# Two-layer conditioned transformer with pooling mixer, causal attention and squared-ReLU MLPs

A Trainium2 kernel in Tile, and a series of changes to it. Each change is traced through the code, then its result is given.

The kernel keeps `x` transposed in SBUF, channels on partitions and 256 tokens along the free axis, and runs layer 0 (window pooling and an MLP) and then layer 1 (attention with a relative bias and an MLP). Weights stream by DMA in the order of `LOADS`, those of `w_pool` into "al" tiles and the rest through five "raw" slots, and `split_hi` on the scalar engine and `split_lo` on the vector engine turn each half chunk of `w_all` into a high and a low float32r tile. The tensor engine accumulates the products in the eight PSUM banks of tag "ps", and the scalar and vector engines evacuate them. `next_tile` counts weight tiles and fires the callbacks stored by `later`, so norms, modulation and evacuation interleave with the matmuls. The framework draws every semaphore from the tracked reads and writes and gives each tile a slot of its tag at its first write.

## The inputs

The reference program's inputs, by name, type and shape:

~~~text
x: float32 [1, 256, 1024]
c: float32 [1, 1024]
rel_bias: float32 [32, 16]
w_mod: float32 [2, 1024, 6144]
b_mod: float32 [2, 6144]
norm_mix: float32 [2, 1024]
norm_mlp: float32 [2, 1024]
w_pool: float32 [1, 4, 256, 256]
pool_scale: float32 [1, 1024]
w_qkv: float32 [1, 1024, 3072]
w_o: float32 [1, 1024, 1024]
w_up: float32 [2, 1024, 4096]
w_down: float32 [2, 4096, 1024]
norm_final: float32 [1024]
~~~

## The kernel

This version passes the check below.

~~~python
from collections import deque
from contextlib import ExitStack
import concourse.bass as bass
import concourse.tile as tile
from concourse import mybir
from concourse._compat import with_exitstack
F32 = mybir.dt.float32
F32R = mybir.dt.float32r
AF = mybir.ActivationFunctionType
ALU = mybir.AluOpType
AX = mybir.AxisListType
PSUM = bass.MemoryType.PSUM
P = 128
S = 256
D = 1024
KD = D // P
FF = 4 * D
KF = FF // P
H = 16
DH = 64
NP = H // 2
WINDOWS = (2, 4, 8, 16)
PAD = 8
EPS = 1e-6
NBUCKET = 32
REV = P - 1 + S
MASKED = -1e30
TPC = 16
HALF = TPC // 2
LO = S + 2
V_BMOD = 0
V_NMIX = V_BMOD + 2 * 6 * KD
V_NMLP = V_NMIX + 2 * KD
V_PSC = V_NMLP + 2 * KD
V_NF = V_PSC + KD
V_C = V_NF + KD
V_RC = V_C + KD
V_ID = V_RC + 4 * 16
V_PICK = V_ID + P
V_ALL = V_PICK + 32
GROUPS = (3, 2, 1, 0)
PAIRS = {f"sh{j}": ((0, 1, j), (0, 0, j)) for j in range(4)}
PAIRS |= {"g32": ((0, 2, 3), (0, 2, 2)), "g10": ((0, 2, 1), (0, 2, 0))}
PAIRS |= {f"mlp{j}": ((0, 4, j), (0, 3, j)) for j in range(1)}
PAIRS |= {f"shift{j}": ((0, 3, j),) for j in (1, 2)}
BY_VECTOR = {"g10", "shift1", "shift2"}
G_UP0, G_UP1, G_QKV, G_WO = 14, 4, 4, 5
def k_major_first(ns, kt, g):
    return [(n, k) for k in range(kt) for n in ns[:g]] + [(n, k) for n in ns[g:] for k in range(kt)]
UP_ORDER = [k_major_first(list(range(KF)), KD, g) for g in (G_UP0, G_UP1)]
DN_ORDER = k_major_first(list(range(KD)), KF, 0)
QKV_SEQ = [(0, 0), (0, 1)]
for _p in range(1, NP):
    QKV_SEQ += [(_p, 0), (_p, 1), (_p - 1, 2)]
QKV_SEQ += [(NP - 1, 2)]
QKV_ORDER = k_major_first([3 * p + j for p, j in QKV_SEQ], KD, G_QKV)
WO_ORDER = k_major_first(list(range(KD)), KD, G_WO)
UP_STEPS = KF * KD // HALF
DN_STEPS = UP_STEPS
QKV_STEPS = 3 * NP * KD // HALF
WO_STEPS = KD * KD // HALF
STEP_DN0 = UP_STEPS
STEP_QKV = STEP_DN0 + DN_STEPS
STEP_WO = STEP_QKV + QKV_STEPS
STEP_UP1 = STEP_WO + WO_STEPS
STEP_DN1 = STEP_UP1 + UP_STEPS
N_STEPS = STEP_DN1 + DN_STEPS
def spread(first, last, n):
    return [first + (last - first) * i // n for i in range(n)]
LATE_MODS = [(0, 5, 0), (1, 1, 0), (0, 5, 1), (1, 1, 1), (0, 5, 2), (1, 1, 2), (0, 5, 3), (1, 1, 3)]
LATE_MODS += [(1, m, j) for m in (0, 2, 4, 3, 5) for j in range(4)]
LATE_STEPS = (
    spread(17, STEP_DN0, 4)
    + spread(STEP_DN0, STEP_QKV - 2, 12)
    + spread(STEP_QKV + 7, STEP_WO - 1, 8)
    + spread(STEP_DN1 - 4, STEP_DN1 + 18, 4)
)
AHEAD = 3
PAIR_GAP = 8
N2_AT, N3_AT = 16, 18
RAW_BUFS = 5
HEAD_STEPS = 12
def load_order():
    order = []
    def pair(name):
        order.extend(("c", name, i) for i in range(2))
    for j in GROUPS:
        pair(f"sh{j}")
        order.append(("p", j))
    pair("g32")
    pair("g10")
    pair("mlp0")
    order.extend([("w0a",), ("w0b",), ("w", 1)])
    order.extend([("m", 0, 4, 1), ("c", "shift1", 0), ("w", 2), ("w", 3), ("m", 0, 4, 2), ("c", "shift2", 0)])
    order.extend([("w", 4), ("m", 0, 4, 3), ("m", 0, 3, 3), ("w", 5)])
    late = 0
    for h in range(HEAD_STEPS - AHEAD, N_STEPS):
        while late < len(LATE_STEPS) and LATE_STEPS[late] <= h:
            order.append(("m",) + LATE_MODS[late])
            late += 1
        if (h + AHEAD) % 2 == 0 and h + AHEAD < N_STEPS:
            order.append(("w", (h + AHEAD) // 2))
    return order
LOADS = load_order()
@with_exitstack
def tile_hybrid_pool_moba(
    ctx: ExitStack,
    tc: tile.TileContext,
    xT: bass.AP,
    c: bass.AP,
    small: bass.AP,
    rel_bias: bass.AP,
    w_mod: bass.AP,
    w_pool: bass.AP,
    w_all: bass.AP,
    onehot: bass.AP,
    out: bass.AP,
):
    nc = tc.nc
    const = ctx.enter_context(tc.tile_pool(name="const", bufs=1))
    raw_p = ctx.enter_context(tc.tile_pool(name="raw", bufs=RAW_BUFS))
    split_p = ctx.enter_context(tc.tile_pool(name="split", bufs=AHEAD + 1))
    xp = ctx.enter_context(tc.tile_pool(name="xp", bufs=1))
    act = ctx.enter_context(tc.tile_pool(name="act", bufs=1))
    tmp = ctx.enter_context(tc.tile_pool(name="tmp", bufs=2))
    dram = ctx.enter_context(tc.tile_pool(name="dram", bufs=1, space=bass.MemoryType.DRAM))
    ps = ctx.enter_context(tc.tile_pool(name="ps", bufs=8, space=PSUM))
    ctx.enter_context(tc.manual_schedule())
    def bank(name):
        return ps.tile([P, 512], F32, tag="ps", name=name)
    def al_tile(shape, name, dt=F32):
        return act.tile(shape, dt, tag="al", bufs=KF, name=name)
    def hl_tile(name):
        return act.tile([P, 2 * S + 4], F32R, tag="hl", bufs=KD, name=name)
    loaded = {}
    n_issued = [0]
    def raw_tile(name):
        return raw_p.tile([P, TPC * P], F32, tag="raw", name="raw_" + name)
    def issue():
        i = n_issued[0]
        if i == len(LOADS):
            return
        n_issued[0] += 1
        key = LOADS[i]
        half = HALF * P
        if key[0] == "p":
            t = al_tile([P, 4 * P], f"wp{key[1]}")
            nc.sync.dma_start(t, w_pool[0][:, key[1] * 4 * P : (key[1] + 1) * 4 * P])
        elif key[0] == "w0a":
            t = loaded["w", 0] = raw_tile("w_0")
            nc.sync.dma_start(t[:, :half], w_all[0][:, :half])
        elif key[0] == "w0b":
            t = loaded["w", 0]
            nc.sync.dma_start(t[:, half:], w_all[0][:, half:])
        else:
            if key[0] == "c":
                layer, m, j = PAIRS[key[1]][key[2]]
                src = w_mod[layer, m * 4 + j]
            else:
                src = w_mod[key[1], key[2] * 4 + key[3]] if key[0] == "m" else w_all[key[1]]
            t = raw_tile("_".join(str(a) for a in key))
            nc.sync.dma_start(t, src)
        loaded[key] = t
        if n_issued[0] < len(LOADS) and LOADS[n_issued[0]][0] in ("p", "w0b"):
            issue()
    vec = const.tile([P, V_ALL], F32, name="vec")
    nc.sync.dma_start(vec, small)
    x = xp.tile([P, KD, S], F32, name="x")
    xs = [x[:, k] for k in range(KD)]
    nc.scalar.dma_start(x, xT.rearrange("p (a b) -> p a b", a=KD))
    for _ in range(RAW_BUFS):
        issue()
    ident = vec[:, V_ID : V_ID + P]
    pick = vec[:, V_PICK : V_PICK + 32]
    rc = vec[:, V_RC : V_RC + 64].rearrange("p (a b) -> p a b", a=4)
    ones = const.tile([P, 1], F32, name="ones")
    nc.vector.memset(ones, 1.0)
    epsc = const.tile([P, 1], F32, name="epsc")
    nc.vector.memset(epsc, EPS)
    warm = const.tile([P, 1], F32, name="warm")
    nc.scalar.activation(warm, ones, AF.Silu)
    ccol = const.tile([P, KD], F32, name="ccol")
    nc.scalar.activation(ccol, vec[:, V_C : V_C + KD], AF.Silu)
    nc.scalar.activation(warm, ones, AF.Sqrt)
    cact = const.tile([P, D], F32, name="cact")
    rb = const.tile([NBUCKET, H], F32, name="rb")
    nc.gpsimd.dma_start(rb, rel_bias)
    oh = const.tile([NBUCKET, S], F32, name="oh")
    nc.gpsimd.dma_start(oh, onehot)
    brow = const.tile([H, REV], F32, name="brow")
    nc.gpsimd.memset(brow[:, : P - 1], MASKED)
    ready = deque()
    def split_hi(h, between=None):
        raw = loaded["w", h // 2][:, h % 2 * HALF * P : (h % 2 + 1) * HALF * P]
        hi = split_p.tile([P, HALF * P], F32R, tag="whi", name=f"w{h}_hi")
        if between is None:
            nc.scalar.copy(hi, raw)
        else:
            a = HALF // 2 * P
            nc.scalar.copy(hi[:, :a], raw[:, :a])
            between()
            nc.scalar.copy(hi[:, a:], raw[:, a:])
        return raw, hi
    def split_lo(h, raw, hi):
        lo = split_p.tile([P, HALF * P], F32R, tag="wlo", name=f"w{h}_lo")
        nc.vector.tensor_sub(lo, raw, hi.bitcast(F32))
        if h % 2 == 1:
            issue()
        ready.extend((hi[:, t * P : (t + 1) * P], lo[:, t * P : (t + 1) * P]) for t in range(HALF))
    def split(h):
        if h < N_STEPS:
            split_lo(h, *split_hi(h))
    def mm_wide(b, w, hl, start, stop):
        hi, lo = w
        nc.tensor.matmul(b, hi, hl[:, : 2 * S], start=start, stop=False)
        nc.tensor.matmul(b[:, S:], lo, hl[:, :S], start=False, stop=stop)
    def mm_sum(dst, w, xh, xl, start, stop):
        hi, lo = w
        nc.tensor.matmul(dst, hi, xh, start=start, stop=False)
        nc.tensor.matmul(dst[:, :S], hi, xl, start=False, stop=False)
        nc.tensor.matmul(dst, lo, xh, start=False, stop=stop)
    def mm_sums(todo):
        for i in range(3):
            for dst, w, xh, xl, start, stop in todo:
                nc.tensor.matmul(
                    dst, w[i // 2], xl if i == 1 else xh, start=start and i == 0, stop=stop and i == 2
                )
    mods = {(i, m): const.tile([P, KD], F32, name=f"mod{i}_{m}") for i in range(2) for m in range(6)}
    known = set()
    def mod_bias(layer, m, j):
        b0 = V_BMOD + (layer * 6 + m) * KD + 2 * j
        return vec[:, b0 : b0 + 2]
    def mod_dve(key, a):
        layer, m, j = key
        raw = loaded[("m",) + key].rearrange("p (a b) -> p a b", a=2)
        dst = mods[layer, m][:, 2 * j : 2 * j + 2]
        nc.vector.scalar_tensor_tensor(
            raw[:, a], raw[:, a], 1.0, cact, op0=ALU.mult, op1=ALU.mult, accum_out=dst[:, a : a + 1]
        )
        if a == 1:
            nc.vector.tensor_add(dst, dst, mod_bias(*key))
            known.add(key)
            issue()
    def pair_mm(name, i, region):
        whole = name in BY_VECTOR
        nk = KD if whole else KD // 2
        w = loaded["c", name, i].rearrange("p (k q n) -> p k q n", k=nk, q=4)
        cols = slice(0, 64) if whole else slice(0, P)
        for k in range(nk):
            c0 = k if whole else i * nk + k
            for q in range(4):
                nc.tensor.matmul(
                    region[32 * q : 32 * q + 32, cols], ccol[:, c0 : c0 + 1].to_broadcast([P, 32]), w[:, k, q],
                    start=c0 == 0, stop=c0 == KD - 1, skip_group_check=True,
                )
        issue()
    def pair_out(name, i, region, tiles=(0, 1)):
        key = PAIRS[name][i]
        layer, m, j = key
        base = 0 if name in BY_VECTOR else 64 * i
        for a in tiles:
            t = tmp.tile([P, 32], F32, tag="pk", bufs=4, name="pk")
            nc.vector.scalar_tensor_tensor(
                t, region[:, base + a * 32 : base + (a + 1) * 32], mod_bias(*key)[:, a : a + 1], pick,
                op0=ALU.add, op1=ALU.mult, accum_out=mods[layer, m][:, 2 * j + a : 2 * j + a + 1],
            )
        known.add(key)
    def mod(*key):
        for a in range(2):
            mod_dve(key, a)
            yield
    junk = [bank("junk")]
    fill = act.tile([P, 2, S], F32, tag="T", bufs=NP, name="fill")[:, 0]
    nc.vector.memset(fill, 1.0)
    def keep_warm(n):
        for _ in range(n):
            nc.tensor.matmul(junk[0][:, :S], fill[:, :P], fill, start=True, stop=True)
    def weave(*streams):
        streams = list(streams)
        while streams:
            for g in list(streams):
                try:
                    next(g)
                except StopIteration:
                    streams.remove(g)
    def gain(layer, m, v0, g, j0=0, j1=KD):
        assert all((layer, m, j) in known for j in range(j0 // 2, j1 // 2))
        v = v0 + layer * KD
        nc.vector.scalar_tensor_tensor(
            g[:, j0:j1], mods[layer, m][:, j0:j1], 1.0, vec[:, v + j0 : v + j1], op0=ALU.add, op1=ALU.mult
        )
    def modv(layer, m, k=None):
        assert all((layer, m, j) in known for j in (range(4) if k is None else (k // 2,))), (layer, m)
        return mods[layer, m]
    class Rms:
        def __init__(self, name):
            self.name = name
            self.bank = None
            self.sq = {}
            self.acc = None
        def square(self, k):
            if k == 0:
                t = self.acc = xp.tile([P, S], F32, tag="ssq", bufs=1, name=f"{self.name}_acc")
            else:
                t = self.sq[k] = tmp.tile([P, S], F32, tag="sq", bufs=3, name=f"{self.name}_sq{k}")
            nc.scalar.activation(t, xs[k], AF.Square)
        def fold(self, k):
            if k > 0:
                nc.vector.tensor_add(self.acc, self.acc, self.sq.pop(k))
        def sums(self, sq, stop):
            first = self.bank is None
            if first:
                self.bank = bank(f"{self.name}_rms")
            for t in range(2):
                nc.tensor.matmul(
                    self.bank[:, t : t + 1], sq[:, t * P : (t + 1) * P], ones, start=first and t == 0, stop=stop,
                    skip_group_check=True,
                )
        def total(self):
            return self.bank[:, :2]
        def rstd(self):
            n = self.name
            total = self.total()
            s = tmp.tile([P, 2], F32, tag="s", name=f"{n}_s")
            nc.scalar.activation(s, total, AF.Sqrt, scale=1.0 / D, bias=epsc)
            v = tmp.tile([P, 2], F32, tag="v", name=f"{n}_v")
            nc.vector.tensor_scalar(v, total, -0.5 / D, -0.5 * EPS, op0=ALU.mult, op1=ALU.add)
            y = tmp.tile([P, 2], F32, tag="y", name=f"{n}_y")
            nc.vector.reciprocal(y, s)
            q = tmp.tile([P, 2], F32, tag="q", name=f"{n}_q")
            nc.vector.tensor_mul(q, y, y)
            nc.vector.tensor_mul(q, q, v)
            self.r = tmp.tile([P, 2], F32, tag="r", name=f"{n}_r")
            nc.vector.scalar_tensor_tensor(self.r, q, 1.5, y, op0=ALU.add, op1=ALU.mult)
        def spread(self):
            for t in range(2):
                nc.tensor.matmul(
                    self.bank[:, S + t * P : S + (t + 1) * P], self.r[:, t : t + 1].to_broadcast([P, P]), ident,
                    start=True, stop=True,
                )
            return self.bank[:, S : 2 * S]
        def to_sbuf(self):
            R = tmp.tile([P, S], F32, tag="R", name=f"{self.name}_R")
            nc.scalar.copy(R, self.bank[:, S : 2 * S])
            return R
    class WideRms(Rms):
        def sums(self, sq, stop):
            first = self.bank is None
            if first:
                self.bank = bank(f"{self.name}_rms")
            nc.tensor.matmul(self.bank[:, :S], fill[:, :P], sq, start=first, stop=stop)
        def total(self):
            own = tmp.tile([P, 2], F32, tag="own", name=f"{self.name}_own")
            for t in range(2):
                d = tmp.tile([P, S], F32, tag="sq", bufs=3, name=f"{self.name}_d{t}")
                nc.vector.scalar_tensor_tensor(
                    d[:, :P], self.bank[:, t * P : (t + 1) * P], 1.0, ident, op0=ALU.mult, op1=ALU.mult,
                    accum_out=own[:, t : t + 1],
                )
            return own
    def scaled(k, R, name):
        t = al_tile([P, S], f"{name}_xr{k}")
        nc.vector.tensor_mul(t, xs[k], R)
        return t
    def unnormed(name, k, gs):
        t = hl_tile(f"{name}_raw{k}")
        nc.scalar.activation(t[:, :S], xs[k], AF.Copy, scale=gs[:, k : k + 1])
        nc.vector.scalar_tensor_tensor(
            t[:, LO : LO + S], xs[k], gs[:, k : k + 1], t[:, :S].bitcast(F32), op0=ALU.mult, op1=ALU.subtract
        )
        return t
    def shift_columns(t, k, sh):
        nc.scalar.copy(t[:, S : S + 1], sh[:, k : k + 1])
        nc.vector.tensor_sub(t[:, S + 1 : LO], sh[:, k : k + 1], t[:, S : S + 1].bitcast(F32))
    def unnormed_out(b, R, name):
        u = tmp.tile([P, S], F32, tag="u", bufs=5, name=f"{name}_u")
        nc.vector.tensor_mul(u, b[:, :S], R)
        e = tmp.tile([P, 1], F32, tag="b", bufs=4, name=f"{name}_b")
        nc.vector.tensor_reduce(e, b[:, S:LO], axis=AX.X, op=ALU.add)
        return u, e
    def residual(b, k, gate):
        t = tmp.tile([P, S], F32, tag="rt", name="rt")
        nc.scalar.activation(t, b[:, S:], AF.Copy, scale=gate[:, k : k + 1])
        nc.vector.tensor_add(t, t, xs[k])
        nc.vector.scalar_tensor_tensor(xs[k], b[:, :S], gate[:, k : k + 1], t, op0=ALU.mult, op1=ALU.add)
    def residual_sum(src, k, gate):
        nc.vector.scalar_tensor_tensor(xs[k], src, gate[:, k : k + 1], xs[k], op0=ALU.mult, op1=ALU.add)
    rms = Rms("n0")
    sq = [al_tile([P, 2, S], f"n0_sq{i}") for i in range(4)]
    keep_warm(13)
    for i in range(4):
        nc.scalar.activation(sq[i], x[:, 2 * i : 2 * i + 2], AF.Square)
    pms = [bank("pma"), bank("pmb")]
    region = {}
    for i, name in enumerate(["sh3", "sh2", "sh1", "sh0", "g32", ("g10", 0), ("g10", 1), "mlp0"]):
        region[name] = pms[i % 2][:, i // 2 * P : (i // 2 + 1) * P]
    nc.vector.tensor_add(sq[0], sq[0], sq[1])
    nc.vector.tensor_add(sq[2], sq[2], sq[3])
    pair_mm("sh3", 0, region["sh3"])
    for i in (0, 2):
        for a in range(2):
            rms.sums(sq[i][:, a], (i, a) == (2, 1))
    gs = const.tile([P, KD], F32, name="gs0_1")
    def pad_tile(name, clear):
        t = al_tile([P, 2, PAD + S], name)
        if clear:
            nc.gpsimd.memset(t[:, :, :PAD], 0.0)
        return t
    pads = [pad_tile(f"ph{g}", True) for g in range(4)]
    pd = [None] * 4
    def mixer(g):
        w = WINDOWS[g]
        gain(0, 1, V_NMIX, gs, 2 * g, 2 * g + 2)
        sh = mods[0, 0]
        h = pads[g]
        for a in range(2):
            k = 2 * g + a
            nc.scalar.activation(
                h[:, a, PAD:], xr[g][:, a], AF.Identity, bias=sh[:, k : k + 1], scale=gs[:, k : k + 1]
            )
        yield
        cur, step = h, 1
        while step < w:
            nxt = pad_tile(f"win{g}_{step}", 2 * step < w)
            nc.vector.tensor_add(nxt[:, :, PAD:], cur[:, :, PAD:], cur[:, :, PAD - step : PAD + S - step])
            yield
            cur, step = nxt, 2 * step
        pd[g] = al_tile([P, 2, S], f"pd{g}")
        nc.vector.scalar_tensor_tensor(
            pd[g], cur[:, :, PAD:], 1.0 / w, h[:, :, PAD:], op0=ALU.mult, op1=ALU.subtract
        )
        e = tmp.tile([P, 2, 16], F32, tag="pe", name=f"pe{g}")
        nc.vector.tensor_mul(
            e[:, :, : w - 1], cur[:, :, PAD : PAD + w - 1], rc[:, g : g + 1, : w - 1].to_broadcast([P, 2, w - 1])
        )
        nc.vector.tensor_sub(pd[g][:, :, : w - 1], e[:, :, : w - 1], h[:, :, PAD : PAD + w - 1])
    pools = {}
    def pool_products(g):
        b = pools[g] = bank(f"pool{g}")
        wp = loaded["p", g].rearrange("p (t n) -> p t n", t=4)
        for n in range(2):
            for k in range(2):
                nc.tensor.matmul(
                    b[:, n * S : (n + 1) * S], wp[:, 2 * n + k], pd[g][:, k], start=k == 0, stop=k == 1
                )
    g1 = const.tile([P, KD], F32, name="g1p")
    n1 = WideRms("n1")
    sq1 = {}
    def pool_out(g):
        cols = slice(2 * g, 2 * g + 2)
        nc.vector.tensor_mul(g1[:, cols], mods[0, 2][:, cols], vec[:, V_PSC + 2 * g : V_PSC + 2 * g + 2])
        for n in (1, 0):
            residual_sum(pools[g][:, n * S : (n + 1) * S], 2 * g + n, g1)
            sq1[2 * g + n] = al_tile([P, S], f"n1_sq{2 * g + n}")
            nc.scalar.activation(sq1[2 * g + n], xs[2 * g + n], AF.Square)
    def pool_sum(k):
        n1.sums(sq1[k], k == 0)
    def take(name, half):
        pair_mm(name, half, region.get((name, half)) or region[name])
    def given(name, i, tiles=(0, 1)):
        pair_out(name, i, region.get((name, i)) or region[name], tiles)
    def both_given(name):
        for i in range(2):
            given(name, i)
    rms.rstd()
    take("sh3", 1)
    both_given("sh3")
    R = rms.spread().rearrange("p (a b) -> p a b", a=1).to_broadcast([P, 2, S])
    cb = [bank(f"cb{i}") for i in range(2)]
    for k in range(KD):
        i, a = divmod(k, KD // 2)
        nc.tensor.matmul(
            cb[i][:, a * P : (a + 1) * P], ccol[:, k : k + 1].to_broadcast([P, P]), ident, start=True, stop=True
        )
    xr = [None] * 4
    def normed(g):
        xr[g] = al_tile([P, 2, S], f"n0_xr{g}")
        nc.vector.tensor_mul(xr[g], x[:, 2 * g : 2 * g + 2], R)
    normed(3)
    m = [mixer(g) for g in range(4)]
    next(m[3])
    for g in (2, 1, 0):
        normed(g)
    for i in range(2):
        nc.scalar.copy(cact[:, i * D // 2 : (i + 1) * D // 2], cb[i])
    take("sh2", 0)
    keep_warm(3)
    take("sh2", 1)
    keep_warm(3)
    for _ in range(4):
        next(m[3])
    both_given("sh2")
    next(m[2])
    weave(m[3])
    take("sh1", 0)
    pool_products(3)
    take("sh1", 1)
    weave(m[2])
    both_given("sh1")
    next(m[1])
    pool_products(2)
    take("sh0", 0)
    keep_warm(2)
    take("sh0", 1)
    weave(m[1])
    both_given("sh0")
    next(m[0])
    pool_products(1)
    take("g32", 0)
    keep_warm(2)
    weave(m[0])
    take("g32", 1)
    pool_products(0)
    both_given("g32")
    pool_out(3)
    pool_out(2)
    take("g10", 0)
    for k in (7, 6, 5):
        pool_sum(k)
    given("g10", 0)
    pool_out(1)
    take("g10", 1)
    given("g10", 1)
    pool_out(0)
    pool_sum(4)
    pool_sum(3)
    pool_sum(2)
    pool_sum(1)
    pool_sum(0)
    take("mlp0", 0)
    n1.rstd()
    keep_warm(1)
    take("mlp0", 1)
    R1 = n1.spread()
    gs01 = const.tile([P, KD], F32, name="gs0_4")
    junk[0] = bank("junk2")
    keep_warm(2)
    hl = [None] * KD
    class Input:
        def __init__(self, j):
            self.ks = (2 * j, 2 * j + 1)
            self.u = {}
        def gain(self):
            gain(0, 4, V_NMLP, gs01, self.ks[0], self.ks[1] + 1)
        def scaled(self, R, a=None):
            for k in self.ks if a is None else self.ks[a : a + 1]:
                self.u[k] = tmp.tile([P, S], F32, tag="h", bufs=2, name=f"h01_u{k}")
                nc.vector.scalar_tensor_tensor(self.u[k], xs[k], gs01[:, k : k + 1], R, op0=ALU.mult, op1=ALU.mult)
        def high(self, a=None):
            sh = modv(0, 3, self.ks[0])
            for k in self.ks if a is None else self.ks[a : a + 1]:
                hl[k] = hl_tile(f"h01_{k}")
                nc.scalar.activation(hl[k][:, :S], self.u[k], AF.Identity, bias=sh[:, k : k + 1])
        def low(self, k):
            nc.vector.scalar_tensor_tensor(
                hl[k][:, S : 2 * S], self.u[k], modv(0, 3, k)[:, k : k + 1], hl[k][:, :S].bitcast(F32),
                op0=ALU.add, op1=ALU.subtract,
            )
        def all(self, R):
            self.gain()
            self.scaled(R)
            self.high()
            for k in self.ks:
                self.low(k)
    now = [0]
    due = {}
    late = [0]
    def later(d, fn):
        due.setdefault(now[0] + d, []).append(fn)
    def late_mods(h):
        while late[0] < 2 * len(LATE_STEPS) and LATE_STEPS[late[0] // 2] + late[0] % 2 <= h:
            mod_dve(LATE_MODS[late[0] // 2], late[0] % 2)
            late[0] += 1
    def next_tile():
        t = now[0]
        todo = due.pop(t, [])
        while todo:
            for fn in todo:
                fn()
            todo = due.pop(t, [])
        if t % HALF == 0:
            h = t // HALF
            if h >= HEAD_STEPS - AHEAD:
                late_mods(h)
                split(h + AHEAD)
        now[0] += 1
        return ready.popleft()
    def up(layer, hl, R):
        name = f"m{layer}u"
        g = (G_UP0, G_UP1)[layer]
        al = [None] * KF
        banks = {}
        first_tiles = []
        def done(n):
            nm = f"{name}{n}"
            def join():
                b = None
                if R is None:
                    u = tmp.tile([P, S], F32, tag="u", bufs=5, name=f"{nm}_u")
                    nc.scalar.activation(u, banks[n][:, :S], AF.Relu)
                else:
                    u, b = unnormed_out(banks[n], R[0], nm)
                later(1, lambda: square(u, b))
            def square(u, b):
                if R is not None:
                    nc.scalar.activation(u, u, AF.Relu, bias=b)
                if n < g:
                    nc.vector.tensor_mul(u, u, u)
                else:
                    nc.scalar.activation(u, u, AF.Square)
                high(n, u)
            def join_pair():
                u = act.tile([P, 2, S], F32, tag="T", bufs=NP, name=f"{nm}_u")
                nc.scalar.activation(u, banks[n].rearrange("p (a b) -> p a b", a=2), AF.Relu)
                later(1, lambda: square_pair(u))
            def square_pair(u):
                nc.vector.tensor_mul(u, u, u)
                later(3, lambda: high(n - 1, u[:, 0]))
                later(7, lambda: high(n, u[:, 1]))
            def high(n, u):
                t = al_tile([P, 2 * S], f"{name}{n}_al", F32R)
                nc.scalar.copy(t[:, :S], u)
                later(HALF - 1, lambda: low(n, u, t))
            def low(n, u, t):
                nc.vector.tensor_sub(t[:, S:], u, t[:, :S].bitcast(F32))
                al[n] = t
            if n >= g:
                later(0, join)
            elif R is not None:
                later(HALF * n, join)
            elif n % 2 == 1:
                later(PAIR_GAP * (n // 2), join_pair)
        for n, k in UP_ORDER[layer]:
            w = next_tile()
            paired = R is None and n < g and n % 2 == 1
            if k == 0:
                banks[n] = banks[n - 1] if paired else bank(f"{name}{n}")
            t = hl[k]
            if R is None:
                a = S if paired else 0
                last = n % 2 == 1 or n >= g
                args = (banks[n][:, a : a + S], w, t[:, :S], t[:, S : 2 * S], k == 0 and a == 0, k == KD - 1 and last)
                if k == 0 and n < HALF:
                    first_tiles.append(args)
                    if n == HALF - 1:
                        mm_sums(first_tiles)
                else:
                    mm_sum(*args)
            else:
                mm_sum(banks[n][:, :LO], w, t[:, :LO], t[:, LO : LO + S], k == 0, k == KD - 1)
            if k == KD - 1:
                done(n)
        return al
    def matmul_out(banks, n, k, w, t, last_k, wide):
        if wide and n < KD - 1:
            mm_wide(banks[n], w, t, k == 0, k == last_k)
        else:
            mm_sum(banks[n][:, :S], w, t[:, :S], t[:, S:], k == 0, k == last_k)
    def tile_out(banks, n, gate, rms, after, wide, wait=0):
        if n < KD - 1:
            def res():
                if wide:
                    residual(banks[n], n, gate())
                else:
                    residual_sum(banks[n][:, :S], n, gate())
                later(2, lambda: (rms.square(n), after(n)))
                later(4, lambda: rms.fold(n))
            later(wait, res)
        else:
            residual_sum(banks[n][:, :S], n, gate())
            after(n)
            rms.square(n)
    def down(layer, al, rms, after):
        name = f"m{layer}d"
        banks = {}
        for n, k in DN_ORDER:
            w = next_tile()
            if k == 0:
                banks[n] = bank(f"{name}{n}")
            matmul_out(banks, n, k, w, al[k], KF - 1, True)
            if k == KF - 1:
                tile_out(banks, n, lambda n=n: modv(layer, 5, n), rms, after, True)
    def norm_tail(rms, R, at):
        later(at, lambda: (rms.sums(rms.acc, False), rms.sums(rms.sq.pop(KD - 1), True)))
        later(at + 1, rms.rstd)
        def keep():
            rms.spread()
            R[0] = rms.to_sbuf()
        later(at + 10, keep)
    def head(d, *fns):
        def run():
            for fn in fns:
                fn()
        later(d, run)
    def mods_of(m, j):
        return lambda: weave(mod(0, m, j))
    def splits(*hs):
        return lambda: [split(h) for h in hs]
    def take_late(name, half):
        def run():
            if name not in region:
                region[name] = bank("pmc")[:, :P]
            take(name, half)
        return run
    def inputs(j):
        return lambda: Input(j).all(R1)
    first = Input(0)
    for a in range(2):
        given("mlp0", 0, (a,))
        given("mlp0", 1, (a,))
        gain(0, 4, V_NMLP, gs01, a, a + 1)
        first.scaled(R1, a)
    w0 = split_hi(0, lambda: first.high(0))
    first.high(1)
    first.low(0)
    split_lo(0, *w0)
    first.low(1)
    R1 = n1.to_sbuf()
    split(1)
    head(2, splits(2))
    head(6, splits(3))
    head(7, mods_of(4, 1))
    head(14, take_late("shift1", 0), lambda: given("shift1", 0), inputs(1))
    head(18, splits(4))
    head(24, splits(5))
    head(28, splits(6))
    head(33, splits(7))
    head(36, mods_of(4, 2))
    head(43, take_late("shift2", 0), lambda: given("shift2", 0), inputs(2))
    head(44, splits(8))
    head(49, splits(9), mods_of(4, 3))
    head(57, mods_of(3, 3), splits(10), inputs(3))
    head(66, splits(11))
    T = []
    def bias_row():
        pb = bank("pb")
        nc.tensor.matmul(pb[:H, :S], rb, oh, start=True, stop=True)
        nc.vector.tensor_copy(brow[:, P - 1 :], pb[:H, :S])
        bd = dram.tile([H, REV], F32, name="bd")
        nc.gpsimd.dma_start(bd, brow)
        def window(p):
            t = act.tile([P, 2, S], F32, tag="T", bufs=NP, name=f"T{p}")
            nc.sync.dma_start(
                t, bass.AP(tensor=bd.tensor, offset=bd.offset + 2 * p * REV, ap=[[1, P], [REV, 2], [1, S]])
            )
            T.append(t)
        for p in range(NP):
            later(8 + 12 * p, lambda p=p: window(p))
    later(225, bias_row)
    al = up(0, hl, None)
    raws = [None] * KD
    gs10 = const.tile([P, KD], F32, name="gs1_1")
    def before_qkv(n):
        if n % 2 == 0:
            gain(1, 1, V_NMIX, gs10, n, n + 2)
        raws[n] = unnormed("h10", n, gs10)
        for k in range(n if n > KD - 3 else 0 if n == KD - 3 else KD, n + 1):
            shift_columns(raws[k], k, modv(1, 0))
    rms = Rms("n2")
    down(0, al, rms, before_qkv)
    R = [None]
    norm_tail(rms, R, N2_AT)
    class Pair:
        def __init__(self, p):
            self.p = p
            self.qk = None
            self.mx, self.sm, self.rs, self.PT, self.v = {}, {}, {}, {}, None
        def dst(self, j):
            p = self.p
            if self.qk is None:
                self.qk = al_tile([P, 2, S], f"qk{p}")
            if j == 2:
                self.vT = tmp.tile([P, S], F32, tag="vT", name=f"vT{p}")
                return self.vT[:, ::-1]
            return self.qk[:, 0] if j == 0 else self.qk[:, 1, ::-1]
        def done(self, j, b):
            u, e = unnormed_out(b, R[0], f"qkv{self.p}_{j}")
            later(1, lambda: nc.scalar.activation(self.dst(j), u, AF.Identity, bias=e))
            if j == 1:
                later(10, self.scores)
            if j == 2:
                later(9, self.values)
        def scores(self):
            p = self.p
            self.sc = [bank(f"sc{p}_{e}") for e in range(2)]
            for t in range(2):
                n = (t + 1) * P
                for e in range(2):
                    rows = slice(e * DH, (e + 1) * DH)
                    nc.tensor.matmul(
                        self.sc[e][:, t * P : t * P + n], self.qk[rows, 0, t * P : (t + 1) * P],
                        self.qk[rows, 1, S - n :], start=True, stop=True,
                    )
            self.prob = [al_tile([P, 2, (t + 1) * P], f"L{p}_{t}") for t in range(2)]
            for i, (t, e) in enumerate(((0, 0), (0, 1), (1, 0), (1, 1))):
                later(2 + i, lambda t=t, e=e: self.logits(t, e))
                later(10 + i, lambda t=t, e=e: self.exp(t, e))
                later(16 + i, lambda t=t, e=e: self.normalize(t, e))
            later(25, lambda: self.transposes(0))
            later(26, lambda: self.transposes(1))
        def logits(self, t, e):
            n = (t + 1) * P
            L = self.prob[t]
            nc.vector.scalar_tensor_tensor(
                L[:, e], self.sc[e][:, t * P : t * P + n], DH**-0.5, T[self.p][:, e, :n], op0=ALU.mult, op1=ALU.add
            )
            if e == 1:
                self.mx[t] = tmp.tile([P, 2], F32, tag="mx", bufs=4, name=f"mx{self.p}_{t}")
                nc.vector.tensor_reduce(self.mx[t], L, axis=AX.X, op=ALU.max, negate=True)
        def exp(self, t, e):
            L = self.prob[t]
            if e == 0:
                self.sm[t] = tmp.tile([P, 2], F32, tag="sm", bufs=4, name=f"sm{self.p}_{t}")
            nc.scalar.activation(
                L[:, e], L[:, e], AF.Exp, bias=self.mx[t][:, e : e + 1], accum_out=self.sm[t][:, e : e + 1]
            )
            if e == 1:
                self.rs[t] = tmp.tile([P, 2], F32, tag="rs", bufs=4, name=f"rs{self.p}_{t}")
                nc.vector.reciprocal(self.rs[t], self.sm[t])
            if self.p == NP - 1 and t + e == 2:
                nc.scalar.activation(warm, ones, AF.Sqrt)
        def normalize(self, t, e):
            L = self.prob[t][:, e]
            nc.scalar.activation(L, L, AF.Copy, scale=self.rs[t][:, e : e + 1])
        def transposes(self, e):
            p = self.p
            pt = bank(f"pt{p}_{e}")
            for i, src in enumerate((self.prob[0][:, e, :], self.prob[1][:, e, P:], self.prob[1][:, e, :P])):
                nc.tensor.transpose(pt[:, i * P : (i + 1) * P], src, ident)
            PT = al_tile([P, 3 * P], f"PT{p}_{e}")
            later(1, lambda: nc.scalar.copy(PT, pt[:, : 3 * P]))
            self.PT[e] = PT
            self.have()
        def values(self):
            p = self.p
            pv = bank(f"pv{p}")
            for t in range(2):
                nc.tensor.transpose(pv[:, t * P : (t + 1) * P], self.vT[:, t * P : (t + 1) * P], ident)
            self.v = tmp.tile([P, 2, P], F32, tag="v2", name=f"v{p}")
            later(1, lambda: nc.scalar.copy(self.v.rearrange("p a b -> p (a b)"), pv[:, :S]))
            self.have()
        def have(self):
            if self.v is not None and len(self.PT) == 2:
                later(9 if self.p < NP - 1 else 5, self.outputs)
        def outputs(self):
            p = self.p
            po = bank(f"po{p}")
            for e in range(2):
                cols = slice(e * DH, (e + 1) * DH)
                nc.tensor.matmul(po[cols, :S], self.v[:, 1, cols], self.PT[e][:, :S], start=True, stop=False)
                nc.tensor.matmul(po[cols, P:S], self.v[:, 0, cols], self.PT[e][:, S:], start=False, stop=True)
            def split_o():
                o = al_tile([P, 2 * S], f"ol{p}", F32R)
                nc.scalar.copy(o[:, :S], po[:, :S])
                def low():
                    nc.vector.tensor_sub(o[:, S:], po[:, :S], o[:, :S].bitcast(F32))
                    ol[p] = o
                later(1, low)
            later(2, split_o)
    ol = [None] * NP
    pairs = [Pair(p) for p in range(NP)]
    banks = {}
    for i, (n, k) in enumerate(QKV_ORDER):
        w = next_tile()
        p, j = divmod(n, 3)
        if k == 0:
            banks[n] = bank(f"qkv{p}_{j}")
        t = raws[k]
        mm_sum(banks[n][:, :LO], w, t[:, :LO], t[:, LO : LO + S], k == 0, k == KD - 1)
        if k == KD - 1:
            later(4 * (i % G_QKV) if i < G_QKV * KD else 0, lambda p=p, j=j, b=banks[n]: pairs[p].done(j, b))
    raws = [None] * KD
    gs11 = const.tile([P, KD], F32, name="gs1_4")
    def before_mlp1(n):
        if n == 0:
            gain(1, 4, V_NMLP, gs11)
        raws[n] = unnormed("h11", n, gs11)
        shift_columns(raws[n], n, modv(1, 3))
    rms = Rms("n3")
    banks = {}
    for n, k in WO_ORDER:
        w = next_tile()
        if k == 0:
            banks[n] = bank(f"wo{n}")
        matmul_out(banks, n, k, w, ol[k], KD - 1, False)
        if k == KD - 1:
            tile_out(banks, n, lambda: modv(1, 2), rms, before_mlp1, False, 3 * n if n < G_WO else 0)
    R = [None]
    norm_tail(rms, R, N3_AT)
    al = up(1, raws, R)
    rms = Rms("nf")
    zs = [act.tile([P, 2, S], F32, tag="T", bufs=NP, name=f"z{i}") for i in range(KD // 2)]
    def gained(k):
        nc.scalar.activation(
            zs[k // 2][:, k % 2], xs[k], AF.Copy, scale=vec[:, V_NF + k : V_NF + k + 1]
        )
    down(1, al, rms, lambda n: gained(n) if n < KD - 1 else None)
    zT = [[bank(f"zT{t}_{i}") for i in range(2)] for t in range(2)]
    def turned(k):
        for t in range(2):
            a = k % 4 * P
            nc.tensor.transpose(zT[t][k // 4][:, a : a + P], zs[k // 2][:, k % 2, t * P : (t + 1) * P], ident)
    rms.sums(rms.acc, False)
    for k in range(KD // 2):
        turned(k)
    rms.sums(rms.sq.pop(KD - 1), True)
    gained(KD - 1)
    for k in range(KD // 2, KD):
        turned(k)
    rms.rstd()
    for i in range(2):
        for t in range(2):
            y = al_tile([P, D // 2], f"y{t}_{i}")
            r = rms.r[:, t : t + 1]
            if t == 0:
                nc.vector.tensor_scalar_mul(y, zT[t][i], r)
            else:
                nc.scalar.activation(y, zT[t][i], AF.Copy, scale=r)
            nc.sync.dma_start(out[t * P : (t + 1) * P, i * D // 2 : (i + 1) * D // 2], y)
def kernel(x, c, rel_bias, w_mod, b_mod, norm_mix, norm_mlp, w_pool, pool_scale,
           w_qkv, w_o, w_up, w_down, norm_final):
    import numpy as np
    import concourse.bacc as bacc
    from concourse.bass_utils import run_bass_kernel_spmd
    asf = lambda a: np.ascontiguousarray(np.asarray(a))
    def cols(v):
        v = asf(v).reshape(-1, P)
        return v.T
    def chunks(t):
        n = t.shape[0] // TPC
        return asf(t.reshape(n, TPC, P, P).transpose(0, 2, 1, 3).reshape(n, P, TPC * P))
    def tiles(w):
        kt, nt = w.shape[0] // P, w.shape[1] // P
        return w.reshape(kt, P, nt, P).transpose(2, 0, 1, 3)
    x, w_mod, w_pool, w_qkv, w_o, w_up, w_down = (
        asf(a) for a in (x, w_mod, w_pool, w_qkv, w_o, w_up, w_down)
    )
    by_row = w_mod.transpose(0, 2, 1).reshape(2, 24, 2, P, D).transpose(0, 1, 3, 2, 4).reshape(2, 24, P, 2 * D)
    wm = asf(by_row)
    for name, keys in PAIRS.items():
        both = np.concatenate([w_mod[i][:, m * D + 2 * j * P : m * D + 2 * (j + 1) * P] for i, m, j in keys], axis=1)
        if name in BY_VECTOR:
            both = both.reshape(KD, P, -1, 2, 4, 32).transpose(2, 1, 0, 4, 3, 5).reshape(-1, P, 2 * D)
        else:
            both = both.reshape(2, KD // 2, P, 4, 4, 32).transpose(0, 2, 1, 4, 3, 5).reshape(2, P, 2 * D)
        for half, (i, m, j) in enumerate(keys):
            wm[i, 4 * m + j] = both[half]
    wp = np.concatenate([tiles(w_pool[0, g]).reshape(-1, P, P) for g in range(4)])
    def ordered(w, order):
        t = tiles(w)
        return chunks(np.stack([t[n, k] for n, k in order]))
    wqkv = w_qkv[0].reshape(D, 3, NP, P).transpose(0, 2, 1, 3).reshape(D, 3 * D)
    w_all = np.concatenate(
        [ordered(w_up[0], UP_ORDER[0]), ordered(w_down[0], DN_ORDER), ordered(wqkv, QKV_ORDER),
         ordered(w_o[0], WO_ORDER), ordered(w_up[1], UP_ORDER[1]), ordered(w_down[1], DN_ORDER)]
    )
    dist = np.arange(S)
    edges = [int(np.ceil(2.0 ** (4 + 3 * j / 8) - 1e-9)) for j in range(16)]
    bucket = np.array([d if d < 16 else 15 + sum(d >= e for e in edges) for d in dist])
    onehot = (bucket[None, :] == np.arange(NBUCKET)[:, None]).astype(np.float32)
    rcount = np.zeros((P, 4, 16), np.float32)
    for g, w in enumerate(WINDOWS):
        rcount[:, g, :] = 1.0 / np.minimum(np.arange(16) + 1, w).astype(np.float32)
    small = np.concatenate(
        [cols(b_mod), cols(norm_mix), cols(norm_mlp), cols(pool_scale), cols(norm_final), cols(c),
         rcount.reshape(P, 64), np.eye(P, dtype=np.float32),
         np.tile(np.eye(32, dtype=np.float32), (4, 1))],
        axis=1,
    )
    arrays = {
        "xT": asf(x[0].T.reshape(KD, P, S).transpose(1, 0, 2).reshape(P, KD * S)),
        "c": asf(c),
        "small": asf(small),
        "rel_bias": asf(rel_bias),
        "w_mod": wm,
        "w_pool": chunks(wp),
        "w_all": w_all,
        "onehot": onehot,
    }
    nc = bacc.Bacc("TRN2", target_bir_lowering=False, num_devices=1)
    args = [
        nc.dram_tensor(f"in_{n}", a.shape, mybir.dt.from_np(a.dtype), kind="ExternalInput").ap()
        for n, a in arrays.items()
    ]
    o = nc.dram_tensor("out_0", (S, D), F32, kind="ExternalOutput").ap()
    with tile.TileContext(nc) as tc:
        tile_hybrid_pool_moba(tc, *args, o)
    r = run_bass_kernel_spmd(nc, [{f"in_{n}": a for n, a in arrays.items()}], core_ids=[0])
    got = r.results[0]["out_0"]
    return asf(got.reshape(1, S, D))
~~~

## The check

Each version is built for the chip and then run in the instruction-level simulator with its race detector on. The run must end, and the outputs must be finite and agree with the reference within bounds. A version can fail by a data race (a PSUM bank conflict among them), a semaphore race, a deadlock, NaN or inf, wrong values, a read of memory that it has not written, or a refusal by the build. The simulator fills memory that was never written with NaN and refuses most reads of bytes that still belong to an earlier tile. Tile gives a tile its slot at its first write; tiles of one tag take their slots in the order in which the code first writes them, while other ready work may be reordered; a deadlock over slots is found when the kernel is built.

## Change 1, to the kernel above

~~~diff
--- before.py
+++ after.py
@@ -254,11 +254,11 @@
                     start=c0 == 0, stop=c0 == KD - 1, skip_group_check=True,
                 )
         issue()
-    def pair_out(name, i, region, tiles=(0, 1)):
+    def pair_out(name, i, region):
         key = PAIRS[name][i]
         layer, m, j = key
         base = 0 if name in BY_VECTOR else 64 * i
-        for a in tiles:
+        for a in range(2):
             t = tmp.tile([P, 32], F32, tag="pk", bufs=4, name="pk")
             nc.vector.scalar_tensor_tensor(
                 t, region[:, base + a * 32 : base + (a + 1) * 32], mod_bias(*key)[:, a : a + 1], pick,
@@ -316,15 +316,12 @@
                     self.bank[:, t : t + 1], sq[:, t * P : (t + 1) * P], ones, start=first and t == 0, stop=stop,
                     skip_group_check=True,
                 )
-        def total(self):
-            return self.bank[:, :2]
         def rstd(self):
             n = self.name
-            total = self.total()
             s = tmp.tile([P, 2], F32, tag="s", name=f"{n}_s")
-            nc.scalar.activation(s, total, AF.Sqrt, scale=1.0 / D, bias=epsc)
+            nc.scalar.activation(s, self.bank[:, :2], AF.Sqrt, scale=1.0 / D, bias=epsc)
             v = tmp.tile([P, 2], F32, tag="v", name=f"{n}_v")
-            nc.vector.tensor_scalar(v, total, -0.5 / D, -0.5 * EPS, op0=ALU.mult, op1=ALU.add)
+            nc.vector.tensor_scalar(v, self.bank[:, :2], -0.5 / D, -0.5 * EPS, op0=ALU.mult, op1=ALU.add)
             y = tmp.tile([P, 2], F32, tag="y", name=f"{n}_y")
             nc.vector.reciprocal(y, s)
             q = tmp.tile([P, 2], F32, tag="q", name=f"{n}_q")
@@ -340,24 +337,31 @@
                 )
             return self.bank[:, S : 2 * S]
         def to_sbuf(self):
-            R = tmp.tile([P, S], F32, tag="R", name=f"{self.name}_R")
+            R = tmp.tile([P, S], F32, tag="R", bufs=2, name=f"{self.name}_R")
             nc.scalar.copy(R, self.bank[:, S : 2 * S])
             return R
-    class WideRms(Rms):
+    class WideRms:
+        def __init__(self, name):
+            self.name = name
+            self.bank = None
         def sums(self, sq, stop):
             first = self.bank is None
             if first:
                 self.bank = bank(f"{self.name}_rms")
             nc.tensor.matmul(self.bank[:, :S], fill[:, :P], sq, start=first, stop=stop)
-        def total(self):
-            own = tmp.tile([P, 2], F32, tag="own", name=f"{self.name}_own")
-            for t in range(2):
-                d = tmp.tile([P, S], F32, tag="sq", bufs=3, name=f"{self.name}_d{t}")
-                nc.vector.scalar_tensor_tensor(
-                    d[:, :P], self.bank[:, t * P : (t + 1) * P], 1.0, ident, op0=ALU.mult, op1=ALU.mult,
-                    accum_out=own[:, t : t + 1],
-                )
-            return own
+        def rstd(self):
+            n = self.name
+            def row(part, tag="u", bufs=5):
+                return tmp.tile([P, S], F32, tag=tag, bufs=bufs, name=f"{n}_{part}")
+            total = self.bank[:, :S]
+            s, v, y, q, R = row("s"), row("v"), row("y"), row("q"), row("R", "R", 2)
+            nc.scalar.activation(s, total, AF.Sqrt, scale=1.0 / D, bias=epsc)
+            nc.vector.tensor_scalar(v, total, -0.5 / D, -0.5 * EPS, op0=ALU.mult, op1=ALU.add)
+            nc.vector.reciprocal(y, s)
+            nc.vector.tensor_mul(q, y, y)
+            nc.vector.tensor_mul(q, q, v)
+            nc.vector.scalar_tensor_tensor(R, q, 1.5, y, op0=ALU.add, op1=ALU.mult)
+            return R
     def scaled(k, R, name):
         t = al_tile([P, S], f"{name}_xr{k}")
         nc.vector.tensor_mul(t, xs[k], R)
@@ -457,8 +461,8 @@
         n1.sums(sq1[k], k == 0)
     def take(name, half):
         pair_mm(name, half, region.get((name, half)) or region[name])
-    def given(name, i, tiles=(0, 1)):
-        pair_out(name, i, region.get((name, i)) or region[name], tiles)
+    def given(name, i):
+        pair_out(name, i, region.get((name, i)) or region[name])
     def both_given(name):
         for i in range(2):
             given(name, i)
@@ -520,19 +524,20 @@
     given("g10", 0)
     pool_out(1)
     take("g10", 1)
+    pool_sum(4)
     given("g10", 1)
     pool_out(0)
-    pool_sum(4)
     pool_sum(3)
     pool_sum(2)
+    take("mlp0", 0)
     pool_sum(1)
     pool_sum(0)
-    take("mlp0", 0)
-    n1.rstd()
+    R1 = n1.rstd()
     keep_warm(1)
     take("mlp0", 1)
-    R1 = n1.spread()
     gs01 = const.tile([P, KD], F32, name="gs0_4")
+    given("mlp0", 0)
+    gain(0, 4, V_NMLP, gs01, 0, 2)
     junk[0] = bank("junk2")
     keep_warm(2)
     hl = [None] * KD
@@ -705,17 +710,14 @@
     def inputs(j):
         return lambda: Input(j).all(R1)
     first = Input(0)
-    for a in range(2):
-        given("mlp0", 0, (a,))
-        given("mlp0", 1, (a,))
-        gain(0, 4, V_NMLP, gs01, a, a + 1)
-        first.scaled(R1, a)
+    first.scaled(R1, 0)
+    given("mlp0", 1)
+    first.scaled(R1, 1)
     w0 = split_hi(0, lambda: first.high(0))
     first.high(1)
     first.low(0)
     split_lo(0, *w0)
     first.low(1)
-    R1 = n1.to_sbuf()
     split(1)
     head(2, splits(2))
     head(6, splits(3))
~~~

The change makes `n1.rstd` compute the reciprocal root on whole rows of `self.bank[:, :S]` into an SBUF tile `R1`, dropping the diagonal and `spread`, and reorders the `pool_sum`, `take` and `given` calls. Two things are to be checked: whether every column of `n1.bank[:, :S]` holds all eight `sq1` sums before `rstd` reads it, and whether `R1` keeps its "R" slot until `inputs(3)` reads it.

Each `n1.sums` issues `nc.tensor.matmul(self.bank[:, :S], fill[:, :P], sq, start=first, stop=stop)`. `fill` is all ones, so each of the 128 rows receives the channel sums for all 256 tokens. The calls run 7, 6, 5, 4, 3, 2, 1, 0; the first sets `start`, and `k == 0` sets `stop`. `take("mlp0", 0)`, now between 2 and 1, writes `region["mlp0"]` in bank `pmb`. By the PSUM page of the Trainium skill its `start` clears written-bits of that bank only. `n1.rstd()` stands after `pool_sum(0)` and reads the bytes the eight products write, so it is ordered behind the last. Every column holds all eight sums.

`row("R", "R", 2)` puts `R1` in one of two "R" slots, and nothing rebinds the name. The next "R" tile is the copy for `n2`, which takes the second slot. Only the copy for `n3`, during `up(1)`, needs the first, and `inputs(3)` reads at count 57 of `up(0)`, earlier in the code. `R1` keeps its slot. The scratch rows s, v, y and q fill four of five "u" slots.

Verdict: it passes the check.

Result: the version passed the check.

## Change 2, on top of change 1

~~~diff
--- before.py
+++ after.py
@@ -190,16 +190,10 @@
     brow = const.tile([H, REV], F32, name="brow")
     nc.gpsimd.memset(brow[:, : P - 1], MASKED)
     ready = deque()
-    def split_hi(h, between=None):
+    def split_hi(h):
         raw = loaded["w", h // 2][:, h % 2 * HALF * P : (h % 2 + 1) * HALF * P]
         hi = split_p.tile([P, HALF * P], F32R, tag="whi", name=f"w{h}_hi")
-        if between is None:
-            nc.scalar.copy(hi, raw)
-        else:
-            a = HALF // 2 * P
-            nc.scalar.copy(hi[:, :a], raw[:, :a])
-            between()
-            nc.scalar.copy(hi[:, a:], raw[:, a:])
+        nc.scalar.copy(hi, raw)
         return raw, hi
     def split_lo(h, raw, hi):
         lo = split_p.tile([P, HALF * P], F32R, tag="wlo", name=f"w{h}_lo")
@@ -337,30 +331,8 @@
                 )
             return self.bank[:, S : 2 * S]
         def to_sbuf(self):
-            R = tmp.tile([P, S], F32, tag="R", bufs=2, name=f"{self.name}_R")
+            R = tmp.tile([P, S], F32, tag="R", name=f"{self.name}_R")
             nc.scalar.copy(R, self.bank[:, S : 2 * S])
-            return R
-    class WideRms:
-        def __init__(self, name):
-            self.name = name
-            self.bank = None
-        def sums(self, sq, stop):
-            first = self.bank is None
-            if first:
-                self.bank = bank(f"{self.name}_rms")
-            nc.tensor.matmul(self.bank[:, :S], fill[:, :P], sq, start=first, stop=stop)
-        def rstd(self):
-            n = self.name
-            def row(part, tag="u", bufs=5):
-                return tmp.tile([P, S], F32, tag=tag, bufs=bufs, name=f"{n}_{part}")
-            total = self.bank[:, :S]
-            s, v, y, q, R = row("s"), row("v"), row("y"), row("q"), row("R", "R", 2)
-            nc.scalar.activation(s, total, AF.Sqrt, scale=1.0 / D, bias=epsc)
-            nc.vector.tensor_scalar(v, total, -0.5 / D, -0.5 * EPS, op0=ALU.mult, op1=ALU.add)
-            nc.vector.reciprocal(y, s)
-            nc.vector.tensor_mul(q, y, y)
-            nc.vector.tensor_mul(q, q, v)
-            nc.vector.scalar_tensor_tensor(R, q, 1.5, y, op0=ALU.add, op1=ALU.mult)
             return R
     def scaled(k, R, name):
         t = al_tile([P, S], f"{name}_xr{k}")
@@ -448,7 +420,7 @@
                     b[:, n * S : (n + 1) * S], wp[:, 2 * n + k], pd[g][:, k], start=k == 0, stop=k == 1
                 )
     g1 = const.tile([P, KD], F32, name="g1p")
-    n1 = WideRms("n1")
+    n1 = Rms("n1")
     sq1 = {}
     def pool_out(g):
         cols = slice(2 * g, 2 * g + 2)
@@ -459,6 +431,8 @@
             nc.scalar.activation(sq1[2 * g + n], xs[2 * g + n], AF.Square)
     def pool_sum(k):
         n1.sums(sq1[k], k == 0)
+    def fold(k, j):
+        nc.vector.tensor_add(sq1[k], sq1[k], sq1[j])
     def take(name, half):
         pair_mm(name, half, region.get((name, half)) or region[name])
     def given(name, i):
@@ -518,26 +492,30 @@
     both_given("g32")
     pool_out(3)
     pool_out(2)
+    fold(7, 6)
+    fold(5, 4)
     take("g10", 0)
-    for k in (7, 6, 5):
-        pool_sum(k)
+    keep_warm(2)
     given("g10", 0)
     pool_out(1)
+    fold(7, 5)
     take("g10", 1)
-    pool_sum(4)
     given("g10", 1)
     pool_out(0)
+    pool_sum(7)
+    keep_warm(1)
     pool_sum(3)
     pool_sum(2)
-    take("mlp0", 0)
     pool_sum(1)
     pool_sum(0)
-    R1 = n1.rstd()
+    n1.rstd()
     keep_warm(1)
+    take("mlp0", 0)
     take("mlp0", 1)
+    both_given("mlp0")
     gs01 = const.tile([P, KD], F32, name="gs0_4")
-    given("mlp0", 0)
     gain(0, 4, V_NMLP, gs01, 0, 2)
+    R1 = n1.spread()
     junk[0] = bank("junk2")
     keep_warm(2)
     hl = [None] * KD
@@ -547,13 +525,13 @@
             self.u = {}
         def gain(self):
             gain(0, 4, V_NMLP, gs01, self.ks[0], self.ks[1] + 1)
-        def scaled(self, R, a=None):
-            for k in self.ks if a is None else self.ks[a : a + 1]:
+        def scaled(self, R):
+            for k in self.ks:
                 self.u[k] = tmp.tile([P, S], F32, tag="h", bufs=2, name=f"h01_u{k}")
                 nc.vector.scalar_tensor_tensor(self.u[k], xs[k], gs01[:, k : k + 1], R, op0=ALU.mult, op1=ALU.mult)
-        def high(self, a=None):
+        def high(self):
             sh = modv(0, 3, self.ks[0])
-            for k in self.ks if a is None else self.ks[a : a + 1]:
+            for k in self.ks:
                 hl[k] = hl_tile(f"h01_{k}")
                 nc.scalar.activation(hl[k][:, :S], self.u[k], AF.Identity, bias=sh[:, k : k + 1])
         def low(self, k):
@@ -710,14 +688,13 @@
     def inputs(j):
         return lambda: Input(j).all(R1)
     first = Input(0)
-    first.scaled(R1, 0)
-    given("mlp0", 1)
-    first.scaled(R1, 1)
-    w0 = split_hi(0, lambda: first.high(0))
-    first.high(1)
+    first.scaled(R1)
+    w0 = split_hi(0)
+    first.high()
     first.low(0)
     split_lo(0, *w0)
     first.low(1)
+    R1 = n1.to_sbuf()
     split(1)
     head(2, splits(2))
     head(6, splits(3))
~~~

The change makes `n1` a plain `Rms`, adds squares pairwise with `fold` before fewer `pool_sum` calls, and restores `spread` and `to_sbuf` with an undivided `split_hi`. Two things are to be checked: whether `n1.bank[:, :2]` counts each of the eight `sq1` tiles exactly once before `rstd`, and whether `spread` leaves in `n1.bank` the `R1` that `first.scaled` and `to_sbuf` read.

`pool_out(3)` and `pool_out(2)` write `sq1` tiles 7, 6, 5 and 4. `fold(7, 6)` and `fold(5, 4)` come after them, and `fold(7, 5)` leaves the sum of all four in `sq1[7]`. The products are `pool_sum` of 7, 3, 2, 1 and 0, with none for 4, 5 or 6, so each square enters once. `Rms.sums` sets `start` only in the first call at `t == 0`. By the PSUM page of the Trainium skill that clears the written-bits of the whole bank, so column 1 is first overwritten and then added to. `n1.rstd()` follows `pool_sum(0)`.

`spread` multiplies `self.r[:, t : t + 1]`, broadcast to 128 columns, by `ident`, so every row of half `t` receives that half's 128 roots. The second `start=True` clears bits and leaves the first half's data. No later matmul writes `n1.bank`: `keep_warm(2)` goes to `junk2`. `first.scaled(R1)` reads the spread columns as its one PSUM tensor, `to_sbuf` copies them, and the lambdas of `inputs` look up `R1` when they run, so they read the copy.

Verdict: it passes the check.

Result: the version passed the check.

## Change 3, to the kernel above

~~~diff
--- before.py
+++ after.py
@@ -715,7 +715,6 @@
     first.low(0)
     split_lo(0, *w0)
     first.low(1)
-    R1 = n1.to_sbuf()
     split(1)
     head(2, splits(2))
     head(6, splits(3))
~~~

The change deletes `R1 = n1.to_sbuf()`, so `inputs(1)` to `inputs(3)` read `R1` from the PSUM columns that `n1.spread()` returned. Two things are to be checked: whether the eight "ps" slots suffice for the `up(0)` banks, `pmc` and `n1.bank` together until `inputs(3)` has run, and whether `n1.bank[:, S : 2 * S]` keeps the spread values until that last read.

`UP_ORDER[0]` takes 14 values of n for each k, and `paired` puts two of them in one bank. Counts 0 to 13, the k = 0 tiles, therefore open seven "ps" banks, which close only with k = 7, at counts 98 to 111. `n1.bank` is the eighth, held until `inputs(3)` at count 57 has read `R1`. At count 14 `take_late("shift1", 0)` first writes `pmc`, a ninth bank for eight slots.

No slot can come free. The k = 2 products need `hl[2]`, and its `high` reads columns of `mods[0, 3]` that `given("shift1", 0)` makes from `pmc`. `n1.bank` needs the `scaled` reads of all three inputs. Those of `inputs(2)` need the two "h" slots held by `u[2]` and `u[3]`, which `low` frees only after reading the same columns of `mods[0, 3]`. Both paths lead back to `pmc`, so the circle is closed.

As for the second place, no matmul after `n1.spread()` writes `n1.bank`. The values stand, but the kernel deadlocks over the slot that keeps them.

Verdict: it deadlocks.

Result: the version deadlocked.

~~~text
DeadlockException: Deadlock detected!
Tile pmc_786 (needed by I-787, InstMatmult from kernel.py::252) is waiting for a slot of tag 'ps' of pool 'ps' (bufs=8); all of that tag's slots are held by m0u0_722, m0u10_772, m0u12_779, m0u2_727, m0u4_728, m0u6_735, m0u8_765, n1_rms_567.
Tile raw_w_4_819 (needed by I-820, InstDMACopy from kernel.py::162) is waiting for a slot of tag 'raw' of pool 'raw' (bufs=5); all of that tag's slots are held by raw_c_shift1_0_648, raw_c_shift2_0_739, raw_m_0_4_2_733, raw_w_2_683, raw_w_3_720.
If the tiles on a line above must be live at the same time, raise bufs= for their tag or give some of them another tag.
  line 985, in kernel: with tile.TileContext(nc) as tc:
~~~

## Change 4, to the kernel above

~~~diff
--- before.py
+++ after.py
@@ -352,9 +352,9 @@
         def total(self):
             own = tmp.tile([P, 2], F32, tag="own", name=f"{self.name}_own")
             for t in range(2):
-                d = tmp.tile([P, S], F32, tag="sq", bufs=3, name=f"{self.name}_d{t}")
+                d = tmp.tile([P, P], F32, tag="diag", name=f"{self.name}_d{t}")
                 nc.vector.scalar_tensor_tensor(
-                    d[:, :P], self.bank[:, t * P : (t + 1) * P], 1.0, ident, op0=ALU.mult, op1=ALU.mult,
+                    d, self.bank[:, t * P : (t + 1) * P], 1.0, ident, op0=ALU.mult, op1=ALU.mult,
                     accum_out=own[:, t : t + 1],
                 )
             return own
~~~

The change moves the scratch tile `d` in `WideRms.total` from the three-slot "sq" tag to its own "diag" tag of shape `[P, P]`. Two things are to be checked: whether the SBUF pools still fit in a partition with the default two "diag" slots of `tmp` added, and whether `own[:, t : t + 1]` still receives the diagonal of each half of `self.bank`.

A pool reserves all slots of each tag, every slot rounded up to 32 bytes a partition. In `tmp` the `[P, S]`-sized tags take 1024 bytes a slot: three "sq", five "u" and two each of "R", "rt", "h", "vT" and "v2", which is 18432 bytes. "pk" and "pe" add 768, and 28 slots of one or two floats add 896, giving 20096. "diag" brings two more slots of 512 bytes: 21120.

The other pools take 8896 (`const`), 40960 (`raw`), 32768 (`split`), 9216 (`xp`) and 100608 (`act`: 32 slots of 2112, 8 of 2080, 8 of 2048), in all 192448. The SBUF page of the Trainium skill leaves about 208 KiB usable, 212992 bytes, so at most 20544 remain. The kernel above fits with 20096; 21120 do not fit.

The second place holds. All rows of `self.bank[:, :S]` are equal, `ident` keeps token `t * P + p` on partition p, `accum_out` stores it in `own`, and nothing reads `d`. The build still cannot place `tmp`.

Verdict: the build refuses it.

Result: the version was refused by the build.

~~~text
ValueError: Not enough space for pool "tmp" with 20.625 kb per partition, max_allocated=0 in MemoryType.SB. There was 19.90625 kb per partition left
  Pool allocated at kernel.py:125
  line 987, in kernel: tile_hybrid_pool_moba(tc, *args, o)
~~~
